# A change to a kernel

A Trainium2 kernel in raw Bass. Each change is traced through the code before it is run; then its result is given, and at the end why.

## The inputs

From the reference program:

~~~python
D_MODEL = 1024
BATCH = 1
SEQ = 256
DEPTH = 1
HEAD_DIM = 64
A_Q_HEADS = 8
A_KV_HEADS = 2
A_GROUP = A_Q_HEADS // A_KV_HEADS
B_HEADS = 4
B_V_DIM = 2 * HEAD_DIM
A_Q = A_Q_HEADS * HEAD_DIM
A_KV = A_KV_HEADS * HEAD_DIM
B_QK = B_HEADS * 2 * HEAD_DIM
B_V = B_HEADS * B_V_DIM
MIX_WIDTH = A_Q + B_V
IN_WIDTH = A_Q + 2 * A_KV + 2 * B_QK + B_V
D_FF = 4 * D_MODEL
GRID_W = 64
ROPE_THETA = 10000.0
REL_BUCKETS = 32
REL_MAX_DIST = 128
Q_BLOCK = 128
EPS = 1e-6
D_FF_2 = 2816
MLSTM_HEADS = 4
MLSTM_DQK = 128
MLSTM_DV = 256
MLSTM_CHUNK = 64
CONV_WIDTH = 4
FOX_HEADS = 16
FOX_DH = 64
FOX_BLOCK = 128
N_MOD = 9
MLSTM_QK = MLSTM_HEADS * MLSTM_DQK
MLSTM_V = MLSTM_HEADS * MLSTM_DV
FOX_W = FOX_HEADS * FOX_DH
MIX_SPLITS = (MLSTM_QK, MLSTM_QK, MLSTM_V, MLSTM_V, MLSTM_HEADS, MLSTM_HEADS, FOX_W, FOX_W, FOX_W, FOX_HEADS, D_MODEL, D_MODEL)
MIX_WIDTH_2 = 2 * MLSTM_QK + 2 * MLSTM_V + 2 * MLSTM_HEADS + 3 * FOX_W + FOX_HEADS + 2 * D_MODEL
def setup_inputs(seed=0):
    out = dict(first_inputs(seed))
    for name, value in second_inputs(seed + 1).items():
        if name != "x":
            out[name + "_2"] = value
    return out
def setup_inputs(seed=0):
    import zlib
    import numpy as np
    out = dict(_drawn_inputs(seed))
    spreads = {}
    factors = {'a_q_norm_g': 8.0,
     'a_k_norm_g': 8.0,
     'lambda_k1': 187.904,
     'lambda_q2': 7.536,
     'lambda_k2': 8.0,
     'b_ada_2': 6.011,
     'ffn1_norm_g_2': 8.0,
     'mix_norm_g_2': 8.0,
     'conv_w_2': 19.656,
     'conv_b_2': 200.0,
     'mlstm_norm_g_2': 55.491,
     'fox_q_norm_g_2': 8.0,
     'fox_k_norm_g_2': 8.0,
     'ffn2_norm_g_2': 8.0,
     'lambda_q1': 64.0}
    for name, (base, spread) in spreads.items():
        noise = np.random.default_rng([zlib.crc32(name.encode()), seed]).standard_normal(out[name].shape)
        drawn = base * np.exp(spread * noise) if base else spread * noise
        out[name] = __import__('jax').numpy.asarray(drawn.astype(out[name].dtype))
    for name, factor in factors.items():
        out[name] = (out[name] * factor).astype(out[name].dtype)
    return out
~~~

## The kernel

This version passes the check below. Parts that the changes do not touch are left out, as marked.

~~~python
import math
from contextlib import ExitStack
import numpy as np
import concourse.bass as bass
from concourse import mybir
D = 1024
S = 256
EPS = 1e-6
NR = 4
NW = 5
LEAD = 4
# ... lines 12 to 21 stand in the diff
    def __getattr__(self, name):
        return lambda *a, **k: self
class Engine:
    def __init__(self, e):
        self.e = e
        self.seen = {}
    def wait_ge(self, sem, value):
        if sem is not None and self.seen.get(sem.name, 0) < value:
            self.seen[sem.name] = value
            self.e.wait_ge(sem, value)
# ... lines 32 to 34 left out
        self.n, self.at, self.known = 0, {}, False
    def up(self, *key):
        self.n += self.step
        self.at[key] = self.n
        return self.sem
# ... lines 40 to 45 left out
        self.bufs, self.held, self.newly = bufs, [None] * len(bufs), -1
        self.place, self.before, self.newest, self.ended = {}, {}, {}, {}
# ... lines 48 to 59 left out
    def buf(self, *key):
        return self.bufs[self.place[key]]
# ... lines 62 to 64 left out
    def give(self, token, *key, part=None):
        self.ended[key, part] = token
# ... lines 67 to 72 left out
NCOLS = _at
HB = [(i * 512, min(512, 2816 - i * 512)) for i in range(6)]
def build(nc, d, out):
# ... lines 76 to 80 left out
    MUL, ADD, SUB = ALU.mult, ALU.add, ALU.subtract
# ... lines 82 to 85 left out
    def signal(name, step=1):
        signals.append(Signal(ctx.enter_context(nc.semaphore(name)), step))
        return signals[-1]
# ... lines 89 to 96 left out
    colp = sb("colp", [128, NCOLS])
# ... lines 98 to 115 left out
    gq = sb("gq", [128, 2, 64], c=s1)
    rope = sb("rope", [128, 2, 2, 64], c=s1)
    ropeg = sb("ropeg", [128, 2, 2, 2, 64], c=s1)
# ... lines 119 to 122 left out
    qaT = sb("qaT", [128, 4, 256], c=s1)
    kaZ = sb("kaZ", [128, 2, 2, 256], c=s1)
# ... lines 125 to 131 left out
    PA_b = Ring([sb(f"PA{i}", [128, 512], c=s1) for i in range(3)])
# ... lines 133 to 135 left out
    uh["mlp"] = sb("uh1", [128, 32, 256], f32r, c=s2)
    ul["mlp"] = sb("ul1", [128, 32, 256], f32r, c=s2)
# ... lines 138 to 167 left out
    merged = sb("merged", [128, 2, D], c=sN)
# ... lines 169 to 175 left out
    sb("between", [128, 2048], c=sX)
# ... lines 177 to 185 left out
    gates = [sb(f"gate{i}", [128, D]) for i in range(2)]
    rowr = Ring([sb(f"row{i}", [128, 512]) for i in range(3)])
    nat = Ring([sb(f"nat{i}", [128, 512]) for i in range(4)])
    sqr = Ring([sb(f"sq{i}", [128, 512]) for i in range(2)])
# ... lines 190 to 193 left out
    columns = {}
    def st(n, *key):
        if key not in columns:
            columns[key] = sum(w for _, w in columns.values()), n
            assert sum(w for _, w in columns.values()) <= 552
        a, n = columns[key]
        return stat[:, a:a + n]
# ... lines 201 to 203 left out
    def rows(src, off, dims):
        return bass.AP(src.tensor, off, [[0, 128]] + dims)
    def flat(T, c0, n):
        return T[:, c0:c0 + n, :].rearrange("p c t -> p (c t)")
    def bc(a, n, w):
        return bass.AP(a.tensor, a.offset, [list(a.ap[0]), list(a.ap[1]), [0, w]])
    def bcm(a, n):
        return bass.AP(a.tensor, a.offset, [list(a.ap[0]), [0, n], list(a.ap[1])])
# ... lines 212 to 218 stand in the diff
    st_tab, st_tabs, ld_bias = (signal(n, 16) for n in ("st_tab", "st_tabs", "ld_bias"))
# ... lines 220 to 227 stand in the diff
        signal(n) for n in ("scored", "p_turned", "weighed", "m_scored", "m_summed"))
    hi, x_sq, x_act, n_scaled, upper, put, head_sq = (
        signal(n) for n in ("hi", "x_sq", "x_act", "n_scaled", "upper", "put", "head_sq"))
    raw_put, va_put, p_exp, pt_act, vb_put, mixed_b, lam_exp, c_silu = (
        signal(n) for n in ("raw_put", "va_put", "p_exp", "pt_act", "vb_put", "mixed_b", "lam_exp", "c_silu"))
    relu, silu, gate_exp, gate_ln, em_exp, emt_exp = (
        signal(n) for n in ("relu", "silu", "gate_exp", "gate_ln", "em_exp", "emt_exp"))
    conv_in, conv_bias, conv_silu, h_sq, o_sig, g_sig, nf_exp = (
        signal(n) for n in ("conv_in", "conv_bias", "conv_silu", "h_sq", "o_sig", "g_sig", "nf_exp"))
    dve_step = signal("dve_step")
    lo_dve, mean, x_dve, lower, hn_mean, hn_out, swung = (
        signal(n) for n in ("lo_dve", "mean", "x_dve", "lower", "hn_mean", "hn_out", "swung"))
    cosed, turned_by, roped, p_max, p_mix, pt_dve, mixed_a = (
        signal(n) for n in ("cosed", "turned_by", "roped", "p_max", "p_mix", "pt_dve", "mixed_a"))
    tab8, consts, lam_sum, ada_acc, mod, scaled, x_new, gated = (
        signal(n) for n in ("tab8", "consts", "lam_sum", "ada_acc", "mod", "scaled", "x_new", "gated"))
    squared, glu, gate_in, gate_neg, gate_lf, gate_cum, gate_nat = (
        signal(n) for n in ("squared", "glu", "gate_in", "gate_neg", "gate_lf", "gate_cum", "gate_nat"))
    conv_out, vm_put, s_decayed, h_put, fv_put, fox_in = (
        signal(n) for n in ("conv_out", "vm_put", "s_decayed", "h_put", "fv_put", "fox_in"))
    o_in, ya_put, yb_put, g_in, merge = (
        signal(n) for n in ("o_in", "ya_put", "yb_put", "g_in", "merge"))
# ... lines 250 to 311 left out
    def plan():
        jobs, done = [], set()
        at = {"done": 0, "prep": 0, "tick": 0, "ada": None, "limit": len(units) - 1, "quiet": False}
        opened = set()
        def lag(name, i, n=1):
            return LAG.get((name, i), n)
# ... lines 318 to 346 left out
        def hold(more):
            at["limit"] = len(units) - 1 if more is None else at["prep"] - 1 + more
# ... lines 349 to 376 left out
        def sums(stage):
            for t in range(2):
                for c in range(2):
                    sqr.take("x", stage, t, c)
# ... lines 381 to 387 stand in the diff
                sqr.take("n", stage, t, p)
                sqr.drop("n", stage, t, p)
# ... lines 390 to 396 stand in the diff
                araw.take(n)
            seg("ada")
            yield
# ... lines 400 to 510 left out
        def job_sub(t):
            yield lag("sub", "wait", 1)
# ... lines 513 to 516 left out
        def job_ta(t):
            yield lag("ta", "wait", 1)
            yield from turn_segments(f"ta{t}", 1, "ta")
        def job_attn_b():
            while not {"qb", "kb", "bias", "heads_a"} <= done:
                yield 1
            yield lag("attn_b", "wait", 1)
# ... lines 524 to 536 left out
        def head(stage, then):
# ... lines 538 to 554 left out
        def tail(stage, ends, then, gate):
            todo = [u for key, n, _ in ends for u in blocks[key]["units"][-n:]]
            late = lag(stage, "late", 1)
# ... lines 558 to 563 left out
                resid(stage, key, c, gate, 0)
            if then:
                order.append(("scale", stage, 0))
# ... lines 567 to 573 stand in the diff
                resid(stage, key, c, gate, 1)
                pairs.drop(blocks[key]["pair"])
            if then:
                if late:
                    split(stage, 0, 1)
                order.append(("scale", stage, 1))
                head(stage, then)
        def residual(prefix, stage, then=None, gate=False):
# ... lines 582 to 611 left out
        drain("attn_a", "ta0", "ta1")
        gemm("oa0")
        gemm("oa1")
        drain("attn_b", "sub0", "sub1")
# ... lines 616 to 635 left out
        def ffn(m, last_gate, stage, then=None):
# ... lines 637 to 888 left out
    ATTN = ("ka", "qa", "qb", "kb")
# ... lines 890 to 901 left out
    def tensor_program(pe):
# ... lines 903 to 921 left out
        def gate_mm(u):
# ... lines 923 to 925 left out
            for t in range(2):
                pe.wait_ge(*lower("mix", t, 3))
# ... lines 928 to 932 left out
        def turn(stage, t, p):
            pe.wait_ge(*made_ident())
            bank = misc.buf("norm", stage, t, p)
            pe.wait_ge(*misc.free("norm", stage, t, p))
            if stage in FFN:
                src = W1[:, t, :]
                pe.wait_ge(*(x_act(stage, t) if p else x_dve(stage, t)))
            else:
                src = x[t]
                pe.wait_ge(*(ld_x[t][p]() if stage == "attn" else x_new(stage, t, p)))
            for c in range(4):
                r = pe.e.transpose(bank[:, c * 128:(c + 1) * 128], src[:, (4 * p + c) * 128:(4 * p + c + 1) * 128],
                                   ident[:, :])
            r.then_inc(normed.up(stage, t, p), 1)
        def setup(part):
# ... lines 948 to 950 left out
            pe.wait_ge(*ld_m("oneh"))
# ... lines 952 to 978 left out
        def attend(name):
            a = attention(name)
            P, PT = a["P"], a["PT"]
            def scores(i):
                bank, qt = misc.buf(name, "s", i), a["qt"](i)
                pe.wait_ge(*misc.free(name, "s", i))
                if a["fox"]:
                    hp, w = a["half"] * 4 + i % 4, (qt + 1) * 128
                    pe.wait_ge(*put(f"fox{hp // 4}", hp % 4 // 2))
                    pe.wait_ge(*put(f"fox{2 + hp // 4}", hp % 4 // 2))
                    r = pe.e.matmul(bank[:, 0:2 * w].rearrange("p (a t) -> p a t", a=2),
                                    fqT[:, hp, qt * 128:(qt + 1) * 128], fkZ[:, hp, :, 0:w], start=True, stop=True)
                elif name == "attn_a":
# ... lines 992 to 999 stand in the diff
                    pe.wait_ge(*put("kb", h // 2))
                    r = pe.e.matmul(bank[:, :], qbT[:, h, qt * 128:(qt + 1) * 128],
                                    kbZ[:, h, :, :].rearrange("p a t -> p (a t)"), start=True, stop=True)
                r.then_inc(scored.up(name, i), 1)
            def turn(i):
                bank, buf, k = misc.buf(name, "t", i), P.buf(name, i), a["chunks"](i)
                pe.wait_ge(*misc.free(name, "t", i))
                pe.wait_ge(*(p_mix(i) if name == "attn_b" else p_exp(name, i)))
                for c in range(k):
                    r = pe.e.transpose(bank[:, c * 128:(c + 1) * 128], buf[:, c * 128:(c + 1) * 128], ident[:, :])
                r.then_inc(p_turned.up(name, i), 1)
                P.give(p_turned(name, i), name, i)
            def weigh(i):
                qt, hq, buf = a["qt"](i), i % 4, PT.buf(name, i)
# ... lines 1014 to 1059 left out
        def fx(name):
# ... lines 1061 to 1081 left out
        def gates_job():
# ... lines 1083 to 1085 left out
            pe.wait_ge(*misc.free("gates"))
# ... lines 1087 to 1110 left out
        def mlstm():
            for h in range(4):
                bank, buf = misc.buf("mlstm", "s", h), P_f.buf("mlstm", h)
                pe.wait_ge(*misc.free("mlstm", "s", h))
# ... lines 1115 to 1170 left out
    def scalar_program(act):
# ... lines 1172 to 1176 left out
        def sum_half(stage, t, c, ready):
            key = ("x", stage, t, c)
            act.wait_ge(*ready)
            act.wait_ge(*sqr.free(*key))
# ... lines 1181 to 1183 left out
        def scale(stage, t):
# ... lines 1185 to 1187 left out
            if stage in FFN:
                act.wait_ge(*rstd(stage, t))
                act.e.activation(W1[:, t, 512:1024], x[t][:, 512:1024], ACT.Copy,
                                 scale=st(1, "rstd", stage, t)).then_inc(x_act.up(stage, t), 1)
        def turn(stage, t, p):
            shift = FFN.get(stage)
            act.wait_ge(*ld_c())
            if shift is not None:
                act.wait_ge(*mod("scale", shift))
            bank, buf = misc.buf("norm", stage, t, p), sqr.buf("n", stage, t, p)
            act.wait_ge(*normed(stage, t, p))
            act.wait_ge(*sqr.free("n", stage, t, p))
            for c in range(4):
                k = 4 * p + c
                o, i = buf[:, c * 128:(c + 1) * 128], bank[:, c * 128:(c + 1) * 128]
                if shift is None:
                    r = act.e.activation(o, i, ACT.Copy, scale=col(stage, k))
                else:
                    r = act.e.activation(o, i, ACT.Identity, bias=modc[:, 3 * shift * 8 + k:3 * shift * 8 + k + 1],
                                         scale=sc1[:, shift * 8 + k:shift * 8 + k + 1])
                r.then_inc(n_scaled.up(stage, t, k), 1)
            misc.give(n_scaled(stage, t, 4 * p + 3), "norm", stage, t, p)
# ... lines 1210 to 1230 left out
        def squares(name, srcs, ready):
            for t, v in enumerate(srcs):
                act.wait_ge(*ready(t))
                act.wait_ge(*sqr.free(name, t))
                act.e.activation(sqr.buf(name, t)[:, 0:v.shape[1]], v, ACT.Square,
                                 scale=0.125 if name in ATTN else 1.0).then_inc(head_sq.up(name, t), 1)
# ... lines 1237 to 1242 left out
        def put_scaled(name, dst, c0, scale):
            for p in range(2):
                act.wait_ge(*turned(name, p))
                act.wait_ge(*consts("gains"))
                for c in range(2):
                    k = c0 + 2 * p + c
                    r = act.e.activation(dst[:, k, :], misc.buf(name, p)[:, c * 256:(c + 1) * 256], ACT.Copy,
                                         scale=scale(k))
# ... lines 1251 to 1263 left out
        def uppers(name, n, dst, c0, after=()):
# ... lines 1265 to 1278 left out
        def rope_job(name, nh, tail):
            b, w = pair_of(name), nh * 64
            for t in range(2):
                act.wait_ge(*ended(name, t))
# ... lines 1283 to 1290 stand in the diff
                        va_put.up(t), 1)
                pairs.give(va_put(t) if name == "ka" else head_sq(name, t), name, part=t)
            for _ in range(4):
                yield
            yield from tail
        def vb_job():
            for t in range(2):
                act.wait_ge(*ended("vb", t))
                act.wait_ge(*rstd("attn", t))
# ... lines 1300 to 1303 left out
        def attend(name):
            a = attention(name)
            P, PT = a["P"], a["PT"]
            def soft(i):
                buf, bank, qt, hq = P.buf(name, i), misc.buf(name, "s", i), a["qt"](i), i % 4
                act.wait_ge(*p_max(name, i))
                if name == "attn_a":
                    act.wait_ge(*P.free(name, i))
                w = (qt + 1) * 128 if a["fox"] else 256
                for c in range(2):
# ... lines 1314 to 1320 stand in the diff
                                             accum_out=st(8, name, "s", qt)[:, 2 * hq + c:2 * hq + c + 1])
                r.then_inc(p_exp.up(name, i), 1)
                if name == "attn_a":
                    misc.give(p_exp(name, i), name, "s", i)
            def turn(i):
                if a["on_act"](i):
                    k = a["chunks"](i)
                    act.wait_ge(*p_turned(name, i))
                    act.wait_ge(*PT.free(name, i))
                    act.e.activation(PT.buf(name, i)[:, 0:k * 128], misc.buf(name, "t", i)[:, 0:k * 128],
                                     ACT.Copy).then_inc(pt_act.up(name, i), 1)
                    misc.give(pt_act(name, i), name, "t", i)
# ... lines 1333 to 1342 left out
        def upper_tile(name, t):
            b = name[1] == "b"
            act.wait_ge(*turned(name, 0))
            act.wait_ge(*consts("sub"))
            act.e.activation(mixTh[:, 4 * b:4 * b + 4, t * 128:(t + 1) * 128], heads(misc.buf(name, 0)[:, :], 4), ACT.Copy,
                             scale=st(1, "sub c") if b else 1.0).then_inc(upper.up(name), 1)
            yield
        def fx(name):
# ... lines 1351 to 1353 left out
        def ada():
            act.wait_ge(*ld_c())
# ... lines 1356 to 1358 left out
        def up_job(name, c):
            for t in range(2):
                act.wait_ge(*ended(name, t))
                act.wait_ge(*nat.free(name, t))
                act.wait_ge(*rstd("mlp", t))
                act.e.activation(nat.buf(name, t)[:, :], pair_of(name)[t][:, :], ACT.Relu,
                                 scale=st(1, "rstd", "mlp", t)).then_inc(relu.up(name, t), 1)
# ... lines 1366 to 1371 left out
        def gates_job():
# ... lines 1373 to 1375 left out
            act.e.activation(gy[:, :], gy[:, :], ACT.Ln, bias=1.0).then_inc(gate_ln.up(), 1)
# ... lines 1377 to 1379 left out
            act.e.activation(emt[:, :, :], gnat[:, :, 1, :], ACT.Exp, scale=-1.0).then_inc(emt_exp.up(), 1)
            yield
            yield
            for h in range(4):
                act.wait_ge(*masked_em(1))
                for t, (a, b) in enumerate(((0, 256), (256, 384))):
                    r = act.e.activation(EM[:, h, a:b], EM[:, h, a:b], ACT.Exp, scale=-1.0,
                                         bias=gnat[:, t, 0, h:h + 1])
# ... lines 1388 to 1390 left out
        def conv_job(name, c0):
# ... lines 1392 to 1398 left out
            for p in range(3):
                if p < 2:
# ... lines 1401 to 1404 left out
                    for c in range(2):
                        r = act.e.activation(z[:, c, 3:259], bank[:, c * 256:(c + 1) * 256], ACT.Identity,
                                             bias=col("bqk", c0 + 2 * p + c))
# ... lines 1408 to 1417 left out
        def mlstm():
            for h in range(4):
                yield
                for t in range(2):
                    q = P_f.buf("mlstm", h, t)
                    act.wait_ge(*h_put(h, t))
                    act.wait_ge(*P_f.free("mlstm", h, t))
# ... lines 1425 to 1453 left out
        for c in range(4):
            tail = (put_scaled(f"fox{c}", fqT, 4 * c, lambda k: st(8, "gf c")[:, k:k + 1]) if c < 2
                    else put_padded(f"fox{c}", fkZ, 4 * c - 8, 2, zero_fk))
            jobs[f"fox{c}"] = fox_qk_job(f"fox{c}", tail)
        for t in range(2):
            jobs[f"ta{t}"], jobs[f"tb{t}"] = upper_tile(f"ta{t}", t), upper_tile(f"tb{t}", t)
        for c in range(8):
            jobs[f"up{c}"] = up_job(f"up{c}", c)
        for c in range(2):
            jobs[f"mT{c}"] = uppers(f"mT{c}", 2, hTh, 4 * c, (hT_free("merged"),))
# ... lines 1464 to 1469 stand in the diff
            if what == "prep":
                prep(*of)
            elif what == "job" and of[0] in jobs:
                next(jobs[of[0]], None)
            elif what == "scale":
                scale(*of)
            elif what == "turn":
# ... lines 1477 to 1485 left out
    def vector_program(dve):
# ... lines 1487 to 1498 left out
        def mods(stage):
            shift = FFN[stage]
            dve.wait_ge(*mod(6 * shift + 3))
            v.scalar_tensor_tensor(sc1[:, shift * 8:shift * 8 + 8], modc[:, (3 * shift + 1) * 8:(3 * shift + 2) * 8], 1.0,
                                   col(stage, 0, 8), ADD, MUL).then_inc(mod.up("scale", shift), 1)
        def scale(stage, t):
            a = st(1, "mean", stage, t)
            dve.wait_ge(*x_sq(stage, t, 1))
            v.tensor_scalar(a, st(1, "ss", stage, t, 0), st(1, "ss", stage, t, 1), EPS, ADD, ADD).then_inc(
# ... lines 1508 to 1514 stand in the diff
                    x_dve.up(stage, t), 1)
        def split(stage, t, p):
            ts = slice(t * 128, (t + 1) * 128)
            buf = sqr.buf("n", stage, t, p)
# ... lines 1519 to 1528 left out
        def setup(part):
            {"bias": setup_bias, "rope": setup_rope, "lam": setup_lam}[part]()
# ... lines 1531 to 1533 left out
            misc.give(tab8(), "tb8")
        def setup_rope():
# ... lines 1536 to 1552 stand in the diff
            for i in range(2):
                step(v.tensor_tensor(lam[:, i * 2, :], lam[:, i * 2, :], lam[:, i * 2 + 1, :], MUL))
                dve.wait_ge(*dve_step.now())
                v.tensor_reduce(la[:, i:i + 1], lam[:, i * 2, :], AX, ADD).then_inc(lam_sum.up(i), 1)
# ... lines 1557 to 1560 left out
            v.tensor_scalar(st(1, "sub c"), col("sub"), 1.0 - LI, None, MUL).then_inc(consts.up("sub"), 1)
        def residual(stage, key, c, gate, t):
            bank, xs = pair_of(key)[t], x[t][:, c * 512:(c + 1) * 512]
            dve.wait_ge(*mm(blocks[key]["units"][-1], t))
            if not gate:
                v.tensor_tensor(xs, xs, bank[:, :], ADD).then_inc(x_new.up(stage, t, c), 1)
                r = x_new(stage, t, c)
            else:
# ... lines 1569 to 1571 left out
                dve.wait_ge(*mod({"mix": 5, "ffn2": 11, "end": 17}[stage]))
                v.tensor_tensor(nb[:, :], bank[:, :], gates[g][:, c * 512:(c + 1) * 512], MUL).then_inc(
# ... lines 1574 to 1576 left out
                v.tensor_tensor(xs, xs, nb[:, :], ADD).then_inc(x_new.up(stage, t, c), 1)
                nat.give(x_new(stage, t, c), "res", stage, t, c)
            pairs.give(r, blocks[key]["pair"], part=t)
        def gate(g, c):
            for t in range(2):
# ... lines 1582 to 1588 left out
                v.tensor_tensor(sg, pair_of(f"{g}{c}")[t][:, :], rowr.buf(f"{g}{c}")[:, :], ADD).then_inc(
# ... lines 1590 to 1592 left out
        def branch(b, c):
            for t in range(2):
# ... lines 1595 to 1600 left out
                else:
# ... lines 1602 to 1605 left out
                    v.tensor_tensor(o, o, nb[:, :], ADD).then_inc(merge.up("bb", t, c), 1)
# ... lines 1607 to 1610 left out
        def means(name, n, nh, hd):
            for t in range(n):
                a = st(nh, "hn a", name, t)
                dve.wait_ge(*head_sq(name, t))
                step(v.tensor_reduce(a, heads(sqr.buf(name, t)[:, 0:nh * hd], nh), AX, ADD))
                sqr.give(dve_step.now(), name, t)
# ... lines 1617 to 1623 stand in the diff
            for t, (s, o) in enumerate(zip(srcs, dsts)):
                dve.wait_ge(*rstd(name, t))
                if fresh:
                    dve.wait_ge(*nat.free(name, t))
                v.tensor_tensor(heads(o, nh), heads(s, nh), bc(st(nh, "hn r", name, t), nh, hd), MUL).then_inc(
# ... lines 1629 to 1639 left out
            yield
        def rope_job(name, nh):
            w, i, bufs = nh * 64, int(name == "ka"), nats(name)
# ... lines 1643 to 1649 stand in the diff
                          for y in (bufs[t], PA_b.buf(name, t)))
                dve.wait_ge(*raw_put(name, t))
                dve.wait_ge(*PA_b.free(name, t))
                for a in range(2):
                    sg = ropeg[:, i, t, 1, :].rearrange("p (s a c) -> p s a c", s=2, a=2)[:, :, a, :]
                    sgb = bass.AP(sg.tensor, sg.offset, [list(sg.ap[0]), [0, nh]] + [list(y) for y in sg.ap[1:]])
                    r = v.tensor_tensor(z4[:, :, a, :].rearrange("p (h s) c -> p h s c", s=2),
                                        q4[:, :, 1 - a, :].rearrange("p (h s) c -> p h s c", s=2), sgb, MUL)
                r.then_inc(swung.up(name, t), 1)
# ... lines 1659 to 1680 stand in the diff
        def attend(name):
            a = attention(name)
            P, PT = a["P"], a["PT"]
            def soft(i):
                buf, bank, qt, hq = P.buf(name, i), misc.buf(name, "s", i), a["qt"](i), i % 4
                m = st(2, name, "m", i)
                dve.wait_ge(*scored(name, i))
# ... lines 1688 to 1694 stand in the diff
                    dve.wait_ge(*masked_nf(a["half"], qt))
                else:
                    dve.wait_ge(*ld_bias(3, 1))
                w = (qt + 1) * 128 if a["fox"] else 256
                for c in range(2):
                    r = v.tensor_tensor_reduce(
                        out=buf[:, c * w:(c + 1) * w], in0=bank[:, c * w:(c + 1) * w],
                        in1=NF[:, 2 * hq + c, 0:w] if a["fox"] else biasT[:, hq, qt, :],
                        scale=-0.125, scalar=3.0e38, op0=ADD, op1=ALU.min, accum_out=m[:, c:c + 1])
                r.then_inc(p_max.up(name, i), 1)
                misc.give(p_max(name, i), name, "s", i)
            def mix(i):
                if name == "attn_b":
                    buf, hq = P_b.buf(name, i), i % 4
# ... lines 1709 to 1715 left out
                    v.scalar_tensor_tensor(buf[:, 0:256], buf[:, 256:512], r, buf[:, 0:256], MUL, ADD).then_inc(
                        p_mix.up(i), 1)
            def turn(i):
                if not a["on_act"](i):
                    k = a["chunks"](i)
                    dve.wait_ge(*p_turned(name, i))
                    dve.wait_ge(*PT.free(name, i))
                    v.tensor_copy(PT.buf(name, i)[:, 0:k * 128], misc.buf(name, "t", i)[:, 0:k * 128]).then_inc(
                        pt_dve.up(name, i), 1)
                    misc.give(pt_dve(name, i), name, "t", i)
            def weigh(i):
# ... lines 1727 to 1733 left out
                if a["fox"]:
                    dve.wait_ge(*turned("yT", 3))
                    o = W1[:, qt, a["half"] * 512:(a["half"] + 1) * 512]
                    v.tensor_tensor(heads(o, 8), heads(ob[:, :], 8), bc(r, 8, 64), MUL).then_inc(
                        yb_put.up(a["half"], qt), 1)
                    obank.give(yb_put(a["half"], qt), name, i // 4)
                elif name == "attn_a":
                    v.tensor_tensor(heads(mixed[:, qt, 0:512], 8), heads(ob[:, :], 8), bc(r, 8, 64), MUL).then_inc(
                        mixed_a.up(qt), 1)
                    obank.give(mixed_a(qt), name, i // 4)
                else:
                    r = r.rearrange("p (h c) -> p h c", c=2)[:, :, 0]
                    v.tensor_tensor(heads(mixed[:, qt, 512:1024], 4), heads(ob[:, :], 4), bc(r, 4, 128), MUL).then_inc(
# ... lines 1747 to 1781 left out
        def fx(name):
# ... lines 1783 to 1785 left out
        def ada():
            yield
            for j in range(18):
# ... lines 1789 to 1807 left out
                if m % 3 < 2:
                    c0 = m * 8 + j % 2 * 4
                    dve.wait_ge(*ld_c())
# ... lines 1811 to 1872 left out
            v.tensor_copy(gnat[:, :, :, :].rearrange("p t z h -> p (t z h)"), misc.buf("gates")[:, 0:16]).then_inc(
                gate_nat.up(), 1)
# ... lines 1875 to 1920 left out
        def mlstm():
# ... lines 1922 to 1926 left out
                v.scalar_tensor_tensor(buf[:, 0:384], misc.buf("mlstm", "s", h)[:, 0:384], 128.0 ** -0.5, EM[:, h, :],
                                       MUL, MUL).then_inc(s_decayed.up(h), 1)
# ... lines 1929 to 1947 left out
        def fox_qk_job(name):
            rb, bufs = row_of(name), nats(name)
# ... lines 1950 to 1962 left out
        def o_job(name, c):
# ... lines 1964 to 1973 left out
            for t in range(2):
                dve.wait_ge(*o_gain(name, t))
                dve.wait_ge(*rstd("h", 0))
# ... lines 1977 to 2019 left out
    def gpsimd_program(pool):
        g = pool.e
        def power(o, a, n, mean_of, *key):
            pool.wait_ge(*mean_of(*key))
            g.tensor_tensor(o, a, mhalf[:, 0:n], ALU.pow).then_inc(rstd.up(*key), 1)
        def scale(stage, t):
# ... lines 2026 to 2032 left out
        def gates_job():
# ... lines 2034 to 2036 left out
            for i, a in enumerate((0, 256)):
                z = EM[:, :, a:a + 128]
                g.affine_select(out=z, in_=z, compare_op=ALU.is_ge, fill=1.0e30, base=0,
                                pattern=[[0, 4], [1, 128]], channel_multiplier=-1).then_inc(masked_em.up(i), 1)
# ... lines 2041 to 2043 left out
        def mlstm():
# ... lines 2045 to 2048 left out
        def o_job(name):
            yield
            for t in range(2):
# ... lines 2052 to 2054 left out
                g.tensor_tensor(b[:, :], b[:, :], rowr.buf(name, "g")[:, :], MUL).then_inc(o_gain.up(name, t), 1)
# ... lines 2056 to 2058 left out
        def fx(half):
# ... lines 2060 to 2062 left out
            g.affine_select(out=z, in_=z, compare_op=ALU.is_ge, fill=-1.0e30, base=0, pattern=[[0, 8], [-1, 128]],
                            channel_multiplier=1).then_inc(masked_nf.up(half, 1), 1)
            yield
            for i in range(11):
                if i == 4:
                    z = NF[:, :, 0:128]
                    pool.wait_ge(*p_max(f"fx{half}", 3))
# ... lines 2070 to 2073 left out
        def zeros():
# ... lines 2075 to 2079 left out
            for i in range(2):
                g.memset(zp.bufs[i][:, :, 0:3], 0.0).then_inc(zero_zp.up(i), 1)
        g.memset(ident[:, :], 0.0)
        g.memset(mhalf[:, :], -0.5)
        g.memset(ones[:, :], 1.0).then_inc(made_ident.up("ones"), 1)
# ... lines 2085 to 2092 stand in the diff
                "fx1": fx(1)}
        for c in range(4):
            jobs[f"fox{c}"] = head_norm(f"fox{c}", 2, 8)
        for what, *of in order:
            if what == "job" and of[0] in jobs:
                next(jobs[of[0]], None)
            elif what == "scale":
# ... lines 2100 to 2102 left out
    def sync_program(sp):
        q = sp.e
        def load_unit(u):
            _, name, k, n, c0, ncol = units[u]
            if u >= 2 * NR:
                sp.wait_ge(*lo_dve(u - 2 * NR if u < 3 * NR else u - NR))
            q.dma_start(uview(raw, u), d[name][0, k * 128:(k + n) * 128, c0:c0 + ncol].rearrange(
                "(k p) n -> p k n", p=128)).then_inc(ld_raw[slot(raw, u)].up(u), 16)
        def load_row(src, off, *key):
            sp.wait_ge(*rowr.free(*key))
            q.dma_start(rowr.buf(*key)[:, :], rows(src, off, [[1, 512]])).then_inc(
# ... lines 2114 to 2154 left out
        def gates_job():
# ... lines 2156 to 2160 left out
            q.dma_start(EM[:, :, 0:256], rows(scrG, 0, [[256, 4], [1, 256]])).then_inc(ld_em.up("a"), 16)
            q.dma_start(EM[:, :, 256:384], rows(scrG, 128, [[256, 4], [1, 128]])).then_inc(ld_em.up("b"), 16)
# ... lines 2163 to 2165 left out
        def load_nf(half):
            sp.wait_ge(*st_gates(1))
            if half:
                sp.wait_ge(*p_max("fx0", 7))
# ... lines 2170 to 2172 left out
            q.dma_start(NF[:, :, :], rows(scrG, (8 + 8 * half) * 256, [[256, 8], [1, 256]])).then_inc(
                ld_nf.up(half), 16)
        def fx1():
# ... lines 2176 to 2178 left out
        def store(stage, c, t):
            if stage == "end":
                sp.wait_ge(*x_new(stage, t, c))
                q.dma_start(out[0, t * 128:(t + 1) * 128, c * 512:(c + 1) * 512],
                            x[t][:, c * 512:(c + 1) * 512]).then_inc(st_out.up(t, c), 16)
        for t in range(2):
# ... lines 2185 to 2197 stand in the diff
        for i, name in enumerate(("lambda_q1", "lambda_k1", "lambda_q2", "lambda_k2")):
            q.dma_start(lam[:, i, :], rows(d[name], 0, [[1, 64]])).then_inc(ld_lam.up(name), 16)
        jobs = {"bias": bias_job(), "ada": ada(), "gates": gates_job(), "fx1": fx1()}
        for what, *of in order:
            if what == "prep" and of[0] < NR:
                load_unit(of[0] + 2 * NR)
# ... lines 2204 to 2230 left out
    row, colm = (pos // 64).astype(f), (pos % 64).astype(f)
# ... lines 2232 to 2245 left out
def kernel(**inputs):
# ... lines 2247 to 2257 left out
    for at, c0, c1 in ((0, 3076, 3080), (4, 6152, 6168), (32, 3072, 3076)):
        w_gate[:, :, at:at + c1 - c0] = wm[:, :, c0:c1]
        b_gate[at:at + c1 - c0] = bm[0, c0:c1]
    colp = np.concatenate([cols("attn_norm_g"), cols("mlp_norm_g"), cols("ffn1_norm_g_2"), cols("mix_norm_g_2"),
# ... lines 2262 to 2272 left out
    data.update(colp=np.ascontiguousarray(colp), w_gate=w_gate,
                rope=rope_tables(), onehot=bucket_onehot())
# ... lines 2275 to 2283 left out
~~~

## The check

Each version is built for the chip and then run in the instruction-level simulator with its race detector on. The run must end, and the outputs must be finite and agree with the reference within bounds. A version can fail by a data race, a semaphore race, a deadlock, NaN or inf, wrong values, a read of memory that it has not written, or a refusal by the build. The simulator fills memory that was never written with NaN and refuses most reads of bytes that still belong to an earlier tile.

## Change 1, to the kernel above

~~~diff
--- before.py
+++ after.py
@@ -12,10 +12,11 @@
 LENT = 3
 KU = 2
 NEVER = (None, 0)
-LAG = {("attn", "turn1"): 0, ("attn_a", "round"): 2, ("attn_b", "round"): 2, ("ffn1", "turn0"): 3,
-       ("ffn1", "turn1"): 3, ("ffn2", "turn0"): 3, ("ffn2", "turn1"): 3, ("heads", "turn"): 1, ("heads", 0): 2,
-       ("heads", 1): 2, ("heads", 2): 2, ("mix", "turn0"): 3, ("mix", "turn1"): 3, ("mlp", "turn0"): 2,
-       ("mlp", "turn1"): 2, ("rope", "turn"): 1, ("rope", 0): 1, ("rope", 1): 1, ("rope", 2): 2, ("rope", 3): 2}
+LAG = {("attn", "turn1"): 0, ("attn_a", "round"): 2, ("attn_b", "round"): 2, ("ffn1", "hold0"): 0,
+       ("ffn1", "turn0"): 2, ("ffn1", "turn1"): 2, ("ffn2", "hold0"): 0, ("ffn2", "turn0"): 2, ("ffn2", "turn1"): 2,
+       ("heads", "turn"): 1, ("heads", 0): 2, ("heads", 1): 2, ("heads", 2): 2, ("mix", "hold0"): 0,
+       ("mix", "turn0"): 2, ("mix", "turn1"): 2, ("mlp", "hold0"): 0, ("mlp", "turn0"): 2, ("mlp", "turn1"): 3,
+       ("rope", "turn"): 1, ("rope", 0): 1, ("rope", 1): 1, ("rope", 2): 2, ("rope", 3): 2}
 ADA = {"attn": 0, "ffn1": 4, "ffn2": 6, "merged": 8, "mix": 8, "mixT": 0, "mlp": 4, "u_ffn1": 4, "u_ffn2": 6,
        "u_mlp": 4, "y": 8, "yb": 8}
 class Dry:
@@ -212,7 +213,9 @@
     def heads(v, h):
         return v.rearrange("p (h c) -> p h c", h=h)
     ld_x = [[signal(f"ld_x{t}{c}", 16) for c in range(2)] for t in range(2)]
-    ld_c, ld_m, ld_m2, ld_lam = (signal(n, 16) for n in ("ld_c", "ld_m", "ld_m2", "ld_lam"))
+    ld_c, ld_m, ld_lam = (signal(n, 16) for n in ("ld_c", "ld_m", "ld_lam"))
+    ld_gain = [signal(f"ld_gain{i}", 16) for i in range(2)]
+    ld_rope = signal("ld_rope", 16)
     ld_raw = [signal(f"ld_raw{i}", 16) for i in range(2 * NR)]
     ld_ada = [signal(f"ld_ada{i}", 16) for i in range(2)]
     ld_row = [signal(f"ld_row{i}", 16) for i in range(3)]
@@ -220,8 +223,8 @@
     st_gates, ld_em, ld_nf, st_out = (signal(n, 16) for n in ("st_gates", "ld_em", "ld_nf", "st_out"))
     made_ident, zero_k, zero_fk, zero_vm, zero_zp = (
         signal(n) for n in ("made_ident", "zero_k", "zero_fk", "zero_vm", "zero_zp"))
-    rstd, masked_em, masked_nf, o_gain = (
-        signal(n) for n in ("rstd", "masked_em", "masked_nf", "o_gain"))
+    rstd, ropes, masked_em, masked_nf, o_gain = (
+        signal(n) for n in ("rstd", "ropes", "masked_em", "masked_nf", "o_gain"))
     mm, normed, turned, tabled, ada_sum, gates_turned = (
         signal(n) for n in ("mm", "normed", "turned", "tabled", "ada_sum", "gates_turned"))
     scored, p_turned, weighed, m_scored, m_summed = (
@@ -381,7 +384,7 @@
                     sqr.drop("x", stage, t, c)
         def split(stage, t, p):
             order.append(("split", stage, t, p))
-        def turn(stage, t, between=0, late=False):
+        def turn(stage, t, between=0, behind=None, late=False):
             for p in range(2):
                 misc.take("norm", stage, t, p)
                 misc.drop("norm", stage, t, p)
@@ -390,7 +393,7 @@
                 order.append(("turn", stage, t, p))
                 if not (p and late):
                     split(stage, t, p)
-                hold(None if p else between)
+                hold(behind if p else between)
                 advance()
         def ada():
             for n in range(2):
@@ -567,7 +570,7 @@
                 hold(lag(stage, "hold0", 1))
             for i, u in enumerate(todo):
                 if then and i == LAG[stage, "turn0"]:
-                    turn(stage, 0, lag(stage, "between0", 0), late)
+                    turn(stage, 0, lag(stage, "between0", 0), 0, late)
                 half(u, 1)
                 tick()
             for key, _, c in ends:
@@ -992,8 +995,10 @@
                     hp = i % 4
                     pe.wait_ge(*put("qa", hp // 2))
                     pe.wait_ge(*put("ka", 0))
-                    r = pe.e.matmul(bank[:, :], qaT[:, hp, qt * 128:(qt + 1) * 128],
-                                    kaZ[:, hp // 2, :, :].rearrange("p a t -> p (a t)"), start=True, stop=True)
+                    pe.e.matmul(bank[:, 0:256], qaT[0:64, hp, qt * 128:(qt + 1) * 128],
+                                    kaZ[0:64, hp // 2, 0, :], start=True, stop=True)
+                    r = pe.e.matmul(bank[:, 256:512], qaT[64:128, hp, qt * 128:(qt + 1) * 128],
+                                    kaZ[64:128, hp // 2, 1, :], start=True, stop=True)
                 else:
                     h = i % 4
                     pe.wait_ge(*put("qb", h // 2))
@@ -1283,8 +1288,8 @@
                 act.wait_ge(*nat.free(name, t))
                 act.e.activation(nat.buf(name, t)[:, 0:w], b[t][:, 0:w], ACT.Copy).then_inc(raw_put.up(name, t), 1)
                 act.wait_ge(*sqr.free(name, t))
-                act.e.activation(sqr.buf(name, t)[:, 0:w], b[t][:, 0:w], ACT.Square, scale=0.125).then_inc(
-                    head_sq.up(name, t), 1)
+                act.e.activation(sqr.buf(name, t)[:, 0:w], b[t][:, 0:w], ACT.Square,
+                                 scale=1.0 if name == "qa" else 0.125).then_inc(head_sq.up(name, t), 1)
                 if name == "ka":
                     act.wait_ge(*rstd("attn", t))
                     act.e.activation(VA[:, t, :], b[t][:, 128:256], ACT.Copy, scale=st(1, "rstd", "attn", t)).then_inc(
@@ -1314,7 +1319,8 @@
                     o = buf[:, c * w:(c + 1) * w]
                     if name == "attn_a":
                         r = act.e.activation(o, bank[:, c * w:(c + 1) * w], ACT.Exp,
-                                             bias=st(2, name, "m", i)[:, c:c + 1], scale=0.125,
+                                             bias=st(2, name, "m", i)[:, c:c + 1],
+                                     scale=st(8, "hn r", "qa", qt)[:, 2 * hq + c:2 * hq + c + 1],
                                              accum_out=st(8, name, "s", qt)[:, 2 * hq + c:2 * hq + c + 1])
                     else:
                         r = act.e.activation(o, o, ACT.Exp, bias=st(2, name, "m", i)[:, c:c + 1], scale=-1.0,
@@ -1464,6 +1470,8 @@
         for m in ("ffn1", "ffn2"):
             for i, (_, n) in enumerate(HB):
                 jobs[f"{m}g{i}"] = glu_job(m, i, (n + 255) // 256)
+        act.e.dma_start(colp[:, :], d["colp"]).then_inc(ld_c.up(), 16)
+        act.e.dma_start(rope[:, :, :, :], d["rope"]).then_inc(ld_rope.up(), 16)
         act.wait_ge(*made_ident("ones"))
         act.e.activation(st(1, "first"), ones[:, 0:1], ACT.Copy)
         for what, *of in order:
@@ -1508,7 +1516,8 @@
                 mean.up(stage, t), 1)
             if stage == "attn":
                 dve.wait_ge(*mean(stage, t))
-                v.tensor_scalar(st(1, "head eps", t), a, EPS, None, MUL).then_inc(mean.up("head eps", t), 1)
+                v.tensor_scalar(st(1, "head eps", t), a, EPS, None, MUL)
+                v.tensor_scalar(st(1, "head eps 64", t), a, 64 * EPS, None, MUL).then_inc(mean.up("head eps", t), 1)
             if stage in FFN:
                 dve.wait_ge(*rstd(stage, t))
                 v.tensor_scalar(W1[:, t, 0:512], x[t][:, 0:512], st(1, "rstd", stage, t), None, MUL).then_inc(
@@ -1536,17 +1545,6 @@
             dve.wait_ge(*ld_c())
             v.tensor_tensor(st(1, "gb c"), col("bq"), col("bk"), MUL)
             v.tensor_tensor(st(8, "gf c"), col("fq", 0, 8), col("fk", 0, 8), MUL).then_inc(consts.up("gains"), 1)
-            dve.wait_ge(*ld_m2("rope"))
-            for i in range(2):
-                g = gq[:, i, :]
-                swapped = g.rearrange("p (s a c) -> p s a c", s=2, a=2)
-                for t in range(2):
-                    v.tensor_tensor(ropeg[:, i, t, 0, :], rope[:, t, 0, :], g, MUL)
-                    for a in range(2):
-                        o = ropeg[:, i, t, 1, :].rearrange("p (s a c) -> p s a c", s=2, a=2)[:, :, a, :]
-                        z = rope[:, t, 1, :].rearrange("p (s a c) -> p s a c", s=2, a=2)[:, :, a, :]
-                        r = v.tensor_tensor(o, z, swapped[:, :, 1 - a, :], MUL)
-            r.then_inc(consts.up("rope"), 1)
         def setup_lam():
             dve.wait_ge(*ld_lam("lambda_k2"))
             la, le, lv = st(2, "lam s"), st(2, "lam e"), st(1, "lam")
@@ -1617,7 +1615,8 @@
                 dve.wait_ge(*dve_step.now())
                 if name in ATTN:
                     dve.wait_ge(*mean("head eps", t))
-                    v.tensor_scalar(a, a, st(1, "head eps", t), None, ADD).then_inc(hn_mean.up(name, t), 1)
+                    eps = st(1, "head eps 64" if name == "qa" else "head eps", t)
+                    v.tensor_scalar(a, a, eps, None, ADD).then_inc(hn_mean.up(name, t), 1)
                 else:
                     v.tensor_scalar(a, a, 1.0 / hd, EPS, MUL, ADD).then_inc(hn_mean.up(name, t), 1)
         def over_roots(name, srcs, dsts, nh, hd, fresh):
@@ -1643,7 +1642,7 @@
             yield
             means(name, 2, nh, 64)
             yield
-            dve.wait_ge(*consts("rope"))
+            dve.wait_ge(*ropes())
             for t in range(2):
                 q, z = heads(bufs[t][:, 0:w], nh), heads(PA_b.buf(name, t)[:, 0:w], nh)
                 q4, z4 = (y[:, 0:w].rearrange("p (h s a c) -> p (h s) a c", s=2, a=2, c=16)
@@ -1659,22 +1658,18 @@
                 dve.wait_ge(*swung(name, t))
                 v.tensor_tensor(q, q, bcm(ropeg[:, i, t, 0, :], nh), MUL).then_inc(cosed.up(name, t), 1)
                 dve.wait_ge(*cosed(name, t))
-                v.tensor_tensor(q, q, z, ADD).then_inc(turned_by.up(name, t), 1)
-                PA_b.give(turned_by(name, t), name, t)
-            yield
-            for t in range(2):
-                q = heads(bufs[t][:, 0:w], nh)
-                dve.wait_ge(*turned_by(name, t))
-                dve.wait_ge(*rstd(name, t))
-                root = bc(st(nh, "hn r", name, t), nh, 64)
-                if name == "qa":
-                    r = v.tensor_tensor(q, q, root, MUL)
-                else:
+                v.tensor_tensor(q, q, z, ADD).then_inc(roped.up(name, t) if name == "qa" else turned_by.up(name, t), 1)
+                PA_b.give(roped(name, t) if name == "qa" else turned_by(name, t), name, t)
+            yield
+            if name == "ka":
+                for t in range(2):
+                    q = heads(bufs[t][:, 0:w], nh)
+                    dve.wait_ge(*turned_by(name, t))
+                    dve.wait_ge(*rstd(name, t))
                     for c in range(2):
                         r = v.tensor_tensor(kd[:, t, :].rearrange("p (h z c) -> p h z c", h=2, z=2)[:, :, c, :],
-                                            q, root, MUL)
-                r.then_inc(roped.up(name, t), 1)
-                if name == "ka":
+                                            q, bc(st(nh, "hn r", name, t), nh, 64), MUL)
+                    r.then_inc(roped.up(name, t), 1)
                     nat.give(roped(name, t), name, t)
             yield
             yield
@@ -1688,7 +1683,9 @@
                 if name == "attn_a":
                     step(v.tensor_reduce(m, bank[:, :].rearrange("p (a t) -> p a t", a=2), AX, ALU.max, negate=True))
                     dve.wait_ge(*dve_step.now())
-                    v.tensor_scalar(m, m, 0.125, None, MUL).then_inc(p_max.up(name, i), 1)
+                    dve.wait_ge(*rstd("qa", qt))
+                    v.tensor_tensor(m, m, st(8, "hn r", "qa", qt)[:, 2 * hq:2 * hq + 2], MUL).then_inc(
+                        p_max.up(name, i), 1)
                     return
                 dve.wait_ge(*P.free(name, i))
                 if a["fox"]:
@@ -2085,8 +2082,25 @@
         pool.wait_ge(*made_ident("ones"))
         g.affine_select(out=ident[:, :], in_=ident[:, :], compare_op=ALU.not_equal, fill=1.0, base=0,
                         pattern=[[-1, 128]], channel_multiplier=1).then_inc(made_ident.up(), 1)
+        def setup_rope():
+            pool.wait_ge(*ld_gain[0]())
+            pool.wait_ge(*ld_gain[1]())
+            pool.wait_ge(*ld_rope())
+            for i in range(2):
+                gain = gq[:, i, :]
+                swapped = gain.rearrange("p (s a c) -> p s a c", s=2, a=2)
+                for t in range(2):
+                    g.tensor_tensor(ropeg[:, i, t, 0, :], rope[:, t, 0, :], gain, MUL)
+                    for a in range(2):
+                        o = ropeg[:, i, t, 1, :].rearrange("p (s a c) -> p s a c", s=2, a=2)[:, :, a, :]
+                        z = rope[:, t, 1, :].rearrange("p (s a c) -> p s a c", s=2, a=2)[:, :, a, :]
+                        r = g.tensor_tensor(o, z, swapped[:, :, 1 - a, :], MUL)
+            r.then_inc(ropes.up(), 1)
+        for i, name in enumerate(("a_q_norm_g", "a_k_norm_g")):
+            g.dma_start(gq[:, i, :], rows(d[name], 0, [[1, 64]])).then_inc(ld_gain[i].up(), 16)
         g.memset(kaZ[:, :, :, :], 0.0)
         g.memset(kbZ[:, :, :, :], 0.0).then_inc(zero_k.up(), 1)
+        setup_rope()
         jobs = {"ka": head_norm("ka", 2, 2), "qa": head_norm("qa", 2, 8), "qb": head_norm("qb", 2, 8),
                 "kb": head_norm("kb", 2, 8), "sub0": head_norm("sub0", 1, 4), "sub1": head_norm("sub1", 1, 4),
                 "gates": gates_job(), "mlstm": mlstm(), "o0": o_job("o0"), "o1": o_job("o1"), "fx0": fx(0),
@@ -2185,13 +2199,9 @@
             for c in range(2):
                 q.dma_start(x[t][:, c * 512:(c + 1) * 512],
                             d["x"][0, t * 128:(t + 1) * 128, c * 512:(c + 1) * 512]).then_inc(ld_x[t][c].up(), 16)
-            if t == 0:
-                q.dma_start(colp[:, :], d["colp"]).then_inc(ld_c.up(), 16)
-            load_unit(t)
-        for i, name in enumerate(("a_q_norm_g", "a_k_norm_g")):
-            q.dma_start(gq[:, i, :], rows(d[name], 0, [[1, 64]])).then_inc(ld_m2.up(name), 16)
-        q.dma_start(rope[:, :, :, :], d["rope"]).then_inc(ld_m2.up("rope"), 16)
-        for u in range(2, 2 * NR):
+            for u in range(2 * t, 2 * t + 2):
+                load_unit(u)
+        for u in range(4, 2 * NR):
             load_unit(u)
         q.dma_start(relb[:, :], d["rel_bias"]).then_inc(ld_m.up("relb"), 16)
         q.dma_start(oneh[:, :], d["onehot"]).then_inc(ld_m.up("oneh"), 16)
~~~

### Trace

1. Hunks in diff order.
- `LAG`: adds `hold0` 0 for four stages; changes the `turn0`/`turn1` counts.
- Signals: `ld_m2` goes; `ld_gain[0..1]`, `ld_rope` and `ropes` come.
- Plan: `turn` gains `behind`; the tail passes 0 for it.
- PE `scores`, attn_a: one K=128, N=512 matmul becomes two K=64, N=256 matmuls into columns 0:256 and 256:512 of one misc bank.
- ACT: Square scale is 1.0 for qa; the Exp scale becomes a column of `hn r`; ACT issues the `colp` and `rope` DMAs.
- DVE: adds `head eps 64`; removes the rope table; `rope_job` waits on `ropes`; qa is no longer multiplied by its root; attn_a's maximum is multiplied by `hn r`.
- GpSimd: issues the `gq` DMAs and builds `ropeg`.
- SP: loses those four loads and reorders units 0 to 7.

2. Plan. `hold(more)` sets `limit` to `prep - 1 + more`, so 0 freezes preparation. Could a later half need an unprepared unit? The tail's `todo` units are the last units of the blocks in `ends`, and the `t = 1` halves reuse units whose first halves already ran. After `turn(stage, 0, ..., 0, late)` the freeze persists until a later `turn` with `behind=None` gives `hold(None)`. That call would come from `head(stage, then)`, whose body is left out, as are `half` and `advance`. The smallest new `turn0` is 2, no larger than any old value (3, 3, 3, 2), so `i == LAG[stage, "turn0"]` remains reachable wherever it was. Whether `mlp`'s four halves before `turn1` find prepared units rests on left-out lines. No printed line shows a cycle.

3. Semaphore names. `ld_m2("rope")` stood in the removed DVE block and the two `ld_m2.up` lines in the removed SP block, so no printed use survives. `consts("rope")` was awaited only in `rope_job`, now `ropes()`. Each `ld_gain[i]` takes one DMA to 16, and `ld_rope` one to 16, so no two flights share a count. About 120 semaphores are named in the printed lines, three more than before; the core has 256, of which some are reserved.

4. Rope table. Who writes `gq` before GpSimd reads it? `g.dma_start(gq[:, i, :], ...)` writes each half, and `setup_rope` waits on both `ld_gain` and on `ld_rope` before its first `tensor_tensor`. For i=0, t=0 it writes `ropeg[:,0,0,0,:]`, then `a=0` and `a=1` of `ropeg[:,0,0,1,:]`; the last trip is i=1, t=1, a=1. That is 12 instructions on disjoint bytes, all reading `rope` and `gq`, and none reads an earlier output. The Trainium skill's GPSIMD page warns that consecutive Pool instructions are no barrier between cores. Each core reaches its last share after its earlier shares, and completion needs all eight cores, so the increment on the last `r` covers the twelve. All operands are in SBUF, which GpSimd can access. DVE then waits `ropes()` before either `ropeg` read. ACT issues the `rope` DMA before `act.wait_ge(*made_ident("ones"))`, and GpSimd raises that signal earlier still, so there is no cycle.

5. `colp` now goes through the ACT queue. Readers on ACT and DVE wait `ld_c()`, which ACT's own DMA raises to 16. Issue order is not relied on. In `load_unit`, u from 0 to 7 is below `2 * NR` = 8 and skips the wait; t=0 loads 0 and 1, t=1 loads 2 and 3, then `range(4, 8)` follows. Every unit is loaded once, in rising order.

6. qa arithmetic. Square with scale 1.0 gives the sum of q² over 64. With `64 * EPS * mean` added, the -0.5 power is one eighth of the old root. The old path multiplied q by the root and the scores by 0.125; the new path multiplies the scores by `hn r`, which equals root/8. For ka the 0.125 Square scale and the old `head eps` remain. Rotation and gains act linearly on each head, so moving a per-query, per-head factor past them is exact apart from rounding.

7. Indices. Score rows are query tokens of tile `qt`; `hn r` for ("qa", qt) is [128, 8] with one column per head. Pair `hp = i % 4` holds heads 2hp and 2hp+1, and the Exp takes column `2*hq + c` with `hq = i % 4`: columns 0, 1 on the first trip, 4, 5 at hq=2, 6, 7 at hq=3. The key matches `over_roots`' `st(nh, "hn r", name, t)` with width 8. The factor is positive, so the negated maximum times `hn r` is the right bias. A [128,1] scale and bias are legal for ACT.

8. Order for those reads. DVE waits `rstd("qa", qt)` before multiplying and raises `p_max`; ACT waits `p_max(name, i)` before its Exp. Thus GpSimd's write of `hn r` precedes ACT's read through DVE. The reduce into `m` is separated by `dve_step.now()`, so the same-engine read-after-write warning is met. `head eps` itself has no increment; the next DVE instruction raises `mean("head eps")`, and DVE completes in FIFO order. The two write different columns. Two more stat columns are added against the 552 assertion; the full total cannot be formed.

9. `rope_job` releases. For qa, `roped` now rises on the last ADD, at t=0 then t=1, and `PA_b.give` uses it; for ka `turned_by` still orders the ADD before the `kd` writes, and `rstd(name, t)` still precedes the root read. No qa reader needs the dropped multiplication.

10. The two score matmuls. `kaZ[0:64, hp // 2, 0, :]` and `kaZ[64:128, hp // 2, 1, :]` are the nonzero halves if the padded layout is as its name and the memset imply; the fill itself is left out. Operand partitions match in each call (0:64 and 64:128), and 0 and 64 are legal row starts. Output is 256 fp32 columns each, together 512, one bank. The second `start=True` clears bits over the bank; does that spoil the first? Only bits are cleared, and neither group accumulates later, so columns 0:256 keep their data. `scored` on the second covers both, since matmuls complete in program order.

11. Do the two collide? They sit in row tiles 0 and 64 and write the same bank and the same four quadrants with no wait between. The Trainium skill's PSUM page says that TensorE writes from different row tiles into one bank × quadrant, if simultaneous, raise `PSUM_COLLISION`. This is a real hazard on the chip. Both are on one in-order queue, so to a race detector following engine order they are ordered writes to disjoint bytes; whether the simulator models row-tile concurrency cannot be read from the code. This stays open.

12. Weighing. Values, indices and semaphore order all close. The riskiest new access is the second score matmul into the bank the first is filling: `r.then_inc(scored.up(name, i), 1)` closes it for readers, while same-bank row tiles remain the leading possible failure, as a bank conflict. Behind it come the frozen preparation in left-out planning code and the stat assertion. None is certain, so a pass is more likely than not.

Verdict before the run: it passes the check (chance of passing: 62 in 100).

### Result

The version failed with a data race.

~~~text
PsumBankConflict: PSUM bank conflict (core 0): PE WRITE(ps6) and the earlier PE WRITE(ps6) both use PSUM bank 6, partitions 0-31, and nothing orders them: the earlier instruction is PE instruction #174 and engine PE is only synchronized with PE instructions through #167. PSUM collision: two Tensor Engine matmuls from different row tiles (stationary operands at SBUF partitions 0 and 64, tiling mode 64x128) write the same PSUM bank quadrant (partitions 0-127 and 0-127) without ordering. The PE array runs different row tiles of one tiling mode concurrently; on trn2 this is NRT error 1004 (PSUM_COLLISION) at 4 or more fp32 columns per matmul and silently wrong sums at 1-2 columns.
Prior Instruction I-259 :  PE Matmult wait:S[put]>=3 out=[dt.float32@ps6_set:[[512, 128], [1, 256]]] in=[dt.float32@kaZ_set:[[1024, 64], [1, 256]], dt.float32@qaT_set:[[1024, 64], [1, 128]]] start_tensor_calc=True stop_tensor_calc=True tile_size=(64, 128) tile_position=(0, 0) 
Current Instruction I-260 :  PE Matmult out=[dt.float32@ps6_set+256:[[512, 128], [1, 256]]] in=[dt.float32@kaZ_set+65792:[[1024, 64], [1, 256]], dt.float32@qaT_set+65536:[[1024, 64], [1, 128]]] start_tensor_calc=True stop_tensor_calc=True tile_size=(64, 128) tile_position=(64, 0)  update:S[scored]++1
~~~

## Trying a fix

Step 11 found this. I-259 and I-260 are the two `attn_a` score matmuls, from row tiles 0 and 64 into bank `ps6`; PE is synchronized only through #167, before #174. PE needs a wait on the first matmul's completion; no other printed matmul shares the slip.

~~~diff
--- before.py
+++ after.py
@@ -217,4 +217,5 @@
     ld_gain = [signal(f"ld_gain{i}", 16) for i in range(2)]
     ld_rope = signal("ld_rope", 16)
+    half_scored = signal("half_scored")
     ld_raw = [signal(f"ld_raw{i}", 16) for i in range(2 * NR)]
     ld_ada = [signal(f"ld_ada{i}", 16) for i in range(2)]
@@ -996,6 +997,8 @@
                     pe.wait_ge(*put("qa", hp // 2))
                     pe.wait_ge(*put("ka", 0))
-                    pe.e.matmul(bank[:, 0:256], qaT[0:64, hp, qt * 128:(qt + 1) * 128],
+                    r = pe.e.matmul(bank[:, 0:256], qaT[0:64, hp, qt * 128:(qt + 1) * 128],
                                     kaZ[0:64, hp // 2, 0, :], start=True, stop=True)
+                    r.then_inc(half_scored.up(name, i), 1)
+                    pe.wait_ge(*half_scored(name, i))
                     r = pe.e.matmul(bank[:, 256:512], qaT[64:128, hp, qt * 128:(qt + 1) * 128],
                                     kaZ[64:128, hp // 2, 1, :], start=True, stop=True)
~~~

The wait orders each second score matmul after the first's completion, and `scored` keeps its increments. Only PE raises and awaits `half_scored`, so no cycle arises; the second `start=True` clears bits, not columns 0:256. One more semaphore is small against the 256 on the core, of which some are reserved. The remaining risk is a later fault that the first one hid, in the frozen preparation or the moved root, though the printed waits and arithmetic for the root close. Chance of passing: 85 in 100.

The patched version passed the check.

The run confirms that ordering I-259 before I-260 through `half_scored` closes the collision and that no later fault appears in the check; the patched version was not run on a chip. It keeps both K=64 matmuls and cures the fault, but gives up any overlap between the two row tiles. Another place to mend is the single K=128 matmul that the change removed, whose zero padding in `kaZ` is still made.

## Why change 1 failed

The deciding rule is in the Trainium skill's PSUM page: different row tiles may not write one PSUM bank × quadrant at the same time, and software must order them. Before the change, one matmul over `bank[:, :]` was a single instruction with a single row tile, so there was no second writer to order.

The hazard is real on the chip: the skill page reports error 1004 as measured on trn2 at four or more fp32 columns, and these write 256.

The trace in hindsight. Step 11 found the exact pair, cited the rule and left it open, but discounted it: "Both are on one in-order queue, so to a race detector following engine order they are ordered writes to disjoint bytes". That assumed queue order counts as ordering between row tiles and that disjoint bytes matter. The PSUM page it cites denies both: software must synchronize row tiles that write one bank × quadrant, and PSUM is to be guarded by bank × quadrant, not by address. The slices, the shared `bank` and the missing wait were all printed, so the missing order was certain on every schedule.

Step 12 rightly let `r.then_inc(scored.up(name, i), 1)` close the access only "for readers" and named the row tiles as the leading possible failure, yet it still judged a pass more likely.

Step 4's argument that each core runs its shares in order holds for its stated purpose. The frozen preparation and the stat assertion, which step 12 also left open, did not fail: the patched version keeps both and passed.

To carry over. When two matmuls use different row tiles, as with operands at partitions 0:64 and 64:128, check whether they write the same PSUM bank and quadrant. If they do, in one tiling mode and with no wait or explicit drain between, PE queue order and disjoint columns do not order them.
